# A change to a kernel

A Trainium2 kernel in Tile. Each change is traced through the code before it is run; then its result is given, and at the end why.

## The inputs

From the reference program:

~~~python
D_MODEL = 1024
BATCH = 1
SEQ = 512
DEPTH = 1
SSD_INNER = 2 * D_MODEL
SSD_HEAD_DIM = 64
SSD_HEADS = SSD_INNER // SSD_HEAD_DIM
SSD_GROUPS = 8
SSD_HEADS_PER_GROUP = SSD_HEADS // SSD_GROUPS
SSD_STATE = 128
SSD_CONV = 4
SSD_CHUNK = 128
SSD_CONV_DIM = SSD_INNER + 2 * SSD_GROUPS * SSD_STATE
SC_WIDTH = D_MODEL
SC_KERNEL = 3
N_EXPERTS = 64
TOP_K = 8
N_EXPERT_GROUPS = 8
TOPK_EXPERT_GROUPS = 4
D_EXPERT = 256
ROUTED_SCALE = 2.5
MOE_BLOCK = 128
LN_EPS = 1e-5
RMS_EPS = 1e-5
ALPHA = (2.0 * DEPTH) ** 0.25
BETA = (8.0 * DEPTH) ** -0.25
_IN_SIZES = (SSD_INNER, SSD_CONV_DIM, SSD_HEADS, SC_WIDTH, SC_WIDTH, SC_WIDTH, D_MODEL, D_MODEL)
IN_COLS = int(sum(_IN_SIZES))
IN_SPLITS = [int(v) for v in np.cumsum(_IN_SIZES)[:-1]]
DEPTH_2 = 2
N_MIXERS = 2
N_A = (DEPTH_2 + 1) // 2
N_B = DEPTH_2 // 2
A_HEADS = 16
A_QK_DIM = 64
A_V_DIM = 64
A_KV_RANK = 256
IDX_HEADS = 8
IDX_DIM = 64
TOPK_MAX = 256
A_IN = A_SPLITS[-1] + IDX_HEADS
B_HEADS = 8
B_HEAD_DIM = 64
def setup_inputs(seed=0):
    out = dict(first_inputs(seed))
    for name, value in second_inputs(seed + 1).items():
        if name != "x":
            out[name + "_2"] = value
    return out
def setup_inputs(seed=0):
    import zlib
    import numpy as np
    out = dict(_drawn_inputs(seed))
    spreads = {}
    factors = {'ssd_conv_b': 8.0,
     'ssd_D': 8.0,
     'ssd_norm_w': 3.74,
     'ada_b_2': 3.578,
     'a_kv_norm_2': 8.0,
     'b_subln_2': 8.0}
    for name, (base, spread) in spreads.items():
        noise = np.random.default_rng([zlib.crc32(name.encode()), seed]).standard_normal(out[name].shape)
        drawn = base * np.exp(spread * noise) if base else spread * noise
        out[name] = __import__('jax').numpy.asarray(drawn.astype(out[name].dtype))
    for name, factor in factors.items():
        out[name] = (out[name] * factor).astype(out[name].dtype)
    return out
~~~

## The kernel

This version passes the check below. Parts that the changes do not touch are left out, as marked.

~~~python
import math
from contextlib import ExitStack
from itertools import chain
import numpy as np
import concourse.bass as bass
import concourse.tile as tile
from concourse import mybir
F32 = mybir.dt.float32
F32R = mybir.dt.float32r
BF16 = mybir.dt.bfloat16
I32 = mybir.dt.int32
AF = mybir.ActivationFunctionType
# ... lines 13 to 15 left out
DRAM = bass.MemoryType.DRAM
D = 1024
NE = 64
T = 512
NT = 4
# ... lines 21 to 25 left out
LAM_INIT = 0.8 - 0.6 * math.exp(-0.3)
# ... lines 27 to 36 left out
def layout(x):
# ... lines 38 to 52 left out
    z, xs, B, C, dt, sb, sc, sh, ga, gb = np.split(
# ... lines 54 to 81 left out
    gu = np.concatenate([f("w_gate")[0], f("w_up")[0]], axis=2)
    o["w_gu"] = np.ascontiguousarray(
        gu.reshape(64, 2, 4, 128, 512).transpose(0, 1, 3, 2, 4)).reshape(64, 2, 128, 2048)
# ... lines 85 to 90 left out
    q, ckv, iq, ik, iw = np.split(w, [1024, 1280, 1792, 1856], axis=1)
# ... lines 92 to 118 left out
def body(tc, ins, out, stop=None, dump=None):
    nc = tc.nc
    top = ExitStack()
    V, S, G, PE = nc.vector, nc.scalar, nc.gpsimd, nc.tensor
    def pool(st, name, bufs=1, **kw):
        return st.enter_context(tc.tile_pool(name=name, bufs=bufs, reuse_waits="tile", **kw))
    def dpool(st, name):
        return st.enter_context(tc.tile_pool(name=name, bufs=1, space=DRAM))
    def dma(dst, src):
        return nc.sync.dma_start(dst, src)
    with top:
        cp = pool(top, "const")
        pp = pool(top, "psum", space=PSUM)
        dr = dpool(top, "scratch")
# ... lines 133 to 138 left out
        def nm(s):
            uid[0] += 1
            return f"{s}_{uid[0]}"
        def rsqrt(p, v, n, scale, eps):
            def tile(s, dt=F32, bufs=2):
                return p.tile([128, n], dt, name="rs_" + s, tag=f"rs_{s}{n}", bufs=bufs)
# ... lines 145 to 149 left out
            for _ in range(3):
# ... lines 151 to 161 left out
        def split(raw, hi, lo, eng=V):
            S.copy(hi, raw)
            eng.tensor_sub(lo, raw, hi.bitcast(F32))
        class W:
            def __init__(self, st, raw=3, hl=4, own=True, **kw):
                self.p = pool(st, "wts", **kw)
                self.rp = self.p if own is True else own.rp
                self.raw, self.hl = raw, hl
            def half(self, src, eng=V):
                r = self.rp.tile([128, 1024], F32, tag="raw", bufs=self.raw, name="raw")
                dma(r, src)
                hi = self.p.tile([128, 1024], F32R, tag="hi", bufs=self.hl, name="hi")
                lo = self.p.tile([128, 1024], F32R, tag="lo", bufs=self.hl, name="lo")
                split(r, hi, lo, eng)
                return hi, lo
            def get(self, src, n=KT, eng=V):
                out = [], []
                c = 2048 // n
                for a in range(2):
                    for t, o in zip(self.half(src[:, a * 1024:(a + 1) * 1024], eng), out):
                        for k in range(n // 2):
                            o.append(t[:, k * c:(k + 1) * c])
# ... lines 184 to 202 left out
        def lin_six(ws, act):
            ps = [psum() for _ in range(4)] + [psum("sm", 2) for _ in range(2)]
# ... lines 205 to 207 left out
        def bn(p, xt, st=None):
# ... lines 209 to 226 left out
        def ada_acc(p, w, j, cs, eng, bufs, n, q, ab=1):
            acc = p.tile([128, 512], F32, tag="ada_acc", bufs=ab, name="ada_acc")
            for hf in range(8 // n):
# ... lines 230 to 232 left out
                for k in range(n):
                    kk = hf * n + k
                    if eng is G:
# ... lines 236 to 239 left out
                    elif kk == 0:
                        eng.tensor_scalar(acc, r[:, k, :], cs[:, 0:1], None, op0=OP.mult)
                    else:
                        eng.scalar_tensor_tensor(acc, r[:, k, :], cs[:, kk:kk + 1], acc,
# ... lines 244 to 248 left out
        waiting = []
        def mod_sum(keep=0):
# ... lines 251 to 263 left out
            if name not in modd:
                modd[name] = dr.tile([1, 6 * D], F32, name=f"mod_{name}")
# ... lines 266 to 270 left out
        def mod_unit(p, name, w, brow, bcol, cs, plus, j, eng, n=1):
            mod_sum()
            waiting.append((p, ada_acc(p, w, j, cs, eng, 1 + 2 * n, n, G, n), name, brow, bcol, plus, j))
        class Ahead:
# ... lines 275 to 280 left out
            def step(self):
# ... lines 282 to 284 left out
                if now:
                    (name, _, brow, bcol, cs, plus, j), rs = now
                    acc = self.p.tile([128, 512], F32, tag="ada_acc", bufs=self.sums, name="ada_acc")
                for n in range(4):
                    if new:
                        tiles.append(self.load(new, n))
# ... lines 291 to 296 left out
                if now:
                    waiting.append((self.p, acc, name, brow, bcol, plus, j))
                self.now = (new, tiles) if new else None
        def mod(name, sec):
            return modd[name][:, sec * D:(sec + 1) * D]
        tok = cp.tile([128, 1 + NT], I32, name="tok")
        G.iota(tok[:, 0:1], pattern=[[0, 1]], base=T, channel_multiplier=1)
        G.iota(tok[:, 1:], pattern=[[128, NT]], base=0, channel_multiplier=1)
# ... lines 305 to 309 left out
        hst = top.enter_context(ExitStack())
# ... lines 311 to 315 left out
        wst = top.enter_context(ExitStack())
        w = W(wst, raw=3, hl=4)
        ssd = top.enter_context(ExitStack())
# ... lines 319 to 321 left out
        with ExitStack() as st:
            p = pool(st, "p0", side="right")
            E = mybir.EngineType
            st.enter_context(tc.manual_schedule(engines={E.DVE, E.Activation, E.Pool, E.PE}))
            x0 = []
            for i in range(NT):
                t = p.tile([128, D], F32, name=f"x{i}")
                dma(t, ins["x"][i * 128:(i + 1) * 128, :])
                x0.append(t)
            class Ada:
                def __init__(self, j):
                    self.j, self.raw, self.n = j, [], 0
                    for n in range(4):
                        self.raw.append(p.tile([128, 2, 512], F32, name="w_ada", bufs=8))
                        dma(self.raw[n], ins["w_ada"][j, n // 2][:, n % 2 * 2:n % 2 * 2 + 2, :])
                    self.sums = [p.tile([128, 512], F32, name="sum" + n, bufs=2) for n in "ab"]
                def part(self, n):
                    (a, b), r = self.sums, self.raw[n]
# ... lines 340 to 376 left out
            def turn_x(i):
                xn = p.tile([128, D], F32, name="xn0", bufs=2)
# ... lines 379 to 414 left out
            first_w = w.get(ins["w_in"][0], eng=G)
# ... lines 416 to 431 left out
            split(wdt, wdh, wdl)
        if stop == "h":
            return dump(locals())
        xp = pool(top, "xres", side="right")
        ma = [xp.tile([128, 2, T], F32, tag=f"x{k}", name=f"ma{k}") for k in range(NT)]
        ma = [ma[k // 2][:, k % 2, :] for k in range(KT)]
        with ssd as st:
# ... lines 439 to 452 left out
            with ExitStack() as s2:
# ... lines 454 to 482 left out
            split(dA, dAh, dAl)
# ... lines 484 to 492 left out
            ap_ = pool(st, "ada", side="right")
# ... lines 494 to 499 left out
            def conv_silu(ps, ti, dst):
# ... lines 501 to 505 left out
                th = sp.tile([128, T], F32, tag="cvt", bufs=2, name="cvt")
                S.activation(th, acc, AF.Tanh)
                V.scalar_tensor_tensor(dst, th, 1.0, acc, op0=OP.add, op1=OP.mult)
# ... lines 509 to 514 left out
            def project(g):
# ... lines 516 to 523 left out
                for a in range(2):
                    t = sp.tile([128, T], F32, tag=f"xs{a}", bufs=2, name=f"xs{a}")
                    conv_silu(lin_a(wx, a, hT), 2 * g + a, t)
                    r["x"].append(t)
                    yield
                wz = w.get(ins["w_in"][g * 3 + 2])
                Dr = r["D"] = sp.tile([128, 4], F32, tag="Dr", bufs=2, name="Dr")
# ... lines 531 to 543 left out
            def scan(g):
                r = group.pop(g)
                xs, BT, CT, Dr, gg = r["x"], r["B"], r["C"], r["D"], r["z"]
# ... lines 547 to 621 left out
                for a in range(2):
# ... lines 623 to 627 left out
                    hi = yp.tile([128, T], F32R, tag=f"ynh{kk % 8}", name="ynh")
                    lo = yp.tile([128, T], F32R, tag=f"ynl{kk % 8}", name="ynl")
                    S.activation(hi, ps, AF.Copy, scale=nrm[:, kk:kk + 1])
                    V.scalar_tensor_tensor(lo, ps, nrm[:, kk:kk + 1], hi.bitcast(F32),
                                           op0=OP.mult, op1=OP.subtract)
                    yn[0][kk], yn[1][kk] = hi, lo
            def output(half):
                act = [t[half * 8:half * 8 + 8] for t in yn]
                for mc in range(4):
                    tg, ps = [], []
                    if half:
                        wg = w.get(ins["w_in"][24 + 12 + mc])
                        for a in range(2):
# ... lines 641 to 643 left out
                            tg.append(t)
                            yield
                    wy = w.get(ins["w_ssd_out"][half * 4 + mc])
                    for a in range(2):
                        ps.append(lin_a(wy, a, act, 6, stop=False))
# ... lines 649 to 659 left out
            def run(gen, n=None):
                for _ in range(n or 1000):
# ... lines 662 to 664 left out
            def ada(eng):
                if len(units) > 12:
                    mod_unit(ap_, *units.pop(0), eng)
            run(project(0))
            for g in range(8):
# ... lines 670 to 672 left out
                for n, _ in enumerate(scan(g)):
# ... lines 674 to 677 left out
                for n, _ in enumerate(fill):
# ... lines 679 to 683 left out
        def row(p, tag, src, **kw):
            r = p.tile([128, D], F32, name=tag, tag=tag, **kw)
            load_row(r, src)
            return r
        h2d = dr.tile([T, D], F32, name="h2d")
        x1d = dr.tile([T, D], F32, name="x1d")
        Rd = dr.tile([T + 128, D], F32, name="Rd")
        Td = dr.tile([T * 64, 2], F32, name="Td")
        listst = top.enter_context(ExitStack())
        lists = pool(listst, "lists", side="right")
        mid = top.enter_context(ExitStack())
        mg = pool(mid, "merged", side="right")
        actT = ([mg.tile([128, T], F32R, name=f"ah{k}") for k in range(KT)],
                [mg.tile([128, T], F32R, name=f"al{k}") for k in range(KT)])
        adast = ExitStack()
        ap_ = pool(adast, "ada2", side="right")
        with ExitStack() as st:
# ... lines 701 to 715 left out
            pad = ap_.tile([128, 4, NE, 2], F32, name="pad")
            V.memset(pad, 0.0)
            V.tensor_copy(pad.bitcast(I32)[:, :, :, 0],
                          tok[:, 0:1][:, :, None].to_broadcast([128, 4, NE]))
# ... lines 720 to 735 left out
            order = ExitStack()
            E = mybir.EngineType
            order.enter_context(tc.manual_schedule(engines={E.DVE, E.Activation, E.Pool}))
            more = Ahead(ap_, units, 5)
            more.step()
            for ip in range(4):
                us = []
                for a in range(2):
# ... lines 744 to 756 left out
                    us.append(u)
# ... lines 758 to 761 left out
                for a in range(2):
# ... lines 763 to 765 left out
                    split(us[a], vh[i], vl[i])
            for mc in range(4):
                if mc == 3:
                    adast.close()
                    wxst = top.enter_context(ExitStack())
                    wx = W(wxst, hl=4, own=w, side="right")
                wg = next(ws)
                tg = []
                for a in range(2):
# ... lines 775 to 777 left out
                    tg.append(t)
# ... lines 779 to 792 left out
            order.close()
            first_w = [wx.get(ins["w_o"][c], n=2, eng=G) for c in range(2)]
        def token_tiles():
            return [xp.tile([128, D], F32, tag=f"x{i}", name=f"x{i}") for i in range(NT)]
        xt = token_tiles()
        for i, t in enumerate(xt):
# ... lines 799 to 801 left out
        def out_proj(src, act, i, cache, nk=KT, eng=V):
            while src is not None and len(cache) < 4:
                cache.append(w.get(src[len(cache)], n=2, eng=eng))
# ... lines 805 to 813 left out
        def residual(p, ps, i, g, alpha, acc=None):
            t = p.tile([128, D], F32, tag="rt", bufs=4, name="res")
# ... lines 816 to 820 left out
        def stats(p, src, st=None):
# ... lines 822 to 844 left out
        cnt = cp.tile([128, NE], I32, name="cnt")
# ... lines 846 to 848 left out
        with ExitStack() as st:
            p = pool(st, "o1")
            rw = p.tile([128, KT, NE], F32, tag="rt", bufs=4, name="rw")
            dma(rw, ins["router_w"])
            rwh = p.tile([128, KT, NE], F32R, name="rwh")
            rwl = p.tile([128, KT, NE], F32R, name="rwl")
            split(rw, rwh, rwl)
            rb = p.tile([128, NE], F32, name="rb")
            load_row(rb, ins["router_bias"])
            ei = p.tile([128, NE], F32, name="ei")
            G.iota(ei, pattern=[[1, NE]], base=1, channel_multiplier=0,
                   allow_small_or_imprecise_dtypes=True)
# ... lines 861 to 865 left out
            def small(name, shape=(128, NE), dt=F32, p=p, bufs=2):
                return p.tile(list(shape), dt, name=name, bufs=bufs)
            def logits(i):
                s = slice(i * 128, (i + 1) * 128)
                lg = psum("sm", 2)[:, :NE]
# ... lines 871 to 874 left out
            def choose(i, lg):
# ... lines 876 to 898 left out
                mr, sel, gate = small("mr", bufs=1), small("sel"), small("gate")
# ... lines 900 to 902 left out
                selb.append(p.tile([128, NE], BF16, name=f"selb{i}"))
                V.tensor_copy(selb[i], sel)
                gsum = small("gsum", (128, 1))
                V.tensor_tensor_reduce(gate, sg, sel, 1.0, 0.0, OP.mult, OP.add, gsum)
                V.reciprocal(gsum, gsum)
                return sel, gate, gsum
            def place(i, sel, gate, gsum):
                q = psum("sm", 2)[:, :NE]
# ... lines 911 to 916 left out
                r8, ix = small("r8", (128, 8)), small("ix", (128, 8), I32, lists, 4)
                V.max(r8, rk)
                V.tensor_scalar_add(ix, r8, -1.0)
                pl = small("pl", (128, 8, 2), F32, lists, 4)
                V.tensor_copy(pl.bitcast(I32)[:, :, 0], tok[:, i + 1:i + 2].to_broadcast([128, 8]))
                V.tensor_scalar(gate, gate, gsum, 2.5, op0=OP.mult, op1=OP.mult)
                for j in range(8):
                    jk = small("jk", bufs=1)
                    V.scalar_tensor_tensor(jk, rk, r8[:, j:j + 1], gate, op0=OP.is_equal,
                                           op1=OP.mult, accum_out=pl[:, j, 1:2])
                for j in range(8):
                    d = G.indirect_dma_start(
                        out=Td, out_offset=bass.IndirectOffsetOnAxis(ap=ix[:, j:j + 1], axis=0),
                        in_=pl[:, j, :], in_offset=None)
                    for o_ in sc:
                        tc.declare_no_dep(d.ins, o_.ins, reason="other rows")
                    sc.append(d)
            g1 = row(p, "g1", mod("m1", 2))
            l1g = row(p, "l1g", ins["ln1_g"])
            l1b = row(p, "l1b", ins["ln1_b"])
            s2 = row(p, "s2", mod("m1", 4))
            b2 = row(p, "b2", mod("m1", 3))
            cache = first_w
            def norms(i, ps):
                sm = p.tile([128, 2], F32, name="sm", bufs=2)
                t = residual(p, ps, i, g1, ALPHA, sm[:, 0:1])
                for src, a, b, dst in ((t, l1g, l1b, xt[i]), (xt[i], s2, b2, t)):
                    nb = p.tile([128, 3], F32, name="nb3", bufs=2)
                    V.tensor_scalar(nb[:, 0:1], sm[:, 0:1], -1.0 / D, None, op0=OP.mult)
                    S.activation(dst, src, AF.Square, bias=nb[:, 0:1], accum_out=nb[:, 1:2])
                    r = rsqrt(p, nb[:, 1:2], 1, 1.0 / D, LN_EPS)
                    if i < 2:
                        V.tensor_mul(nb[:, 2:3], nb[:, 0:1], r)
                        S.activation(t, src, AF.Identity, scale=r, bias=nb[:, 2:3])
                        G.tensor_mul(t, t, a)
                        r = 1.0
                    else:
                        V.scalar_tensor_tensor(t, src, nb[:, 0:1], a, op0=OP.add, op1=OP.mult)
                    V.scalar_tensor_tensor(dst, t, r, b, op0=OP.mult, op1=OP.add,
                                           accum_out=sm[:, 0:1])
                dma(h2d[i * 128:(i + 1) * 128, :], t)
                dma(x1d[i * 128:(i + 1) * 128, :], xt[i])
                return t
            with tc.manual_schedule(engines={mybir.EngineType.PE}):
                t, lg, ch = {}, {}, {}
                def product(i):
                    t[i] = norms(i, out_proj(ins["w_o"], actT, i, cache, eng=G))
                def after(i):
                    to_hT(p, t[i], i)
                    lg[i] = logits(i)
                    ch[i] = choose(i, lg[i])
                for i in range(3):
                    product(i)
                after(0)
                product(3)
                wsh = [w.get(ins[n][0], eng=G) for n in ("sh_gate", "sh_up")]
                place(0, *ch[0])
                after(1)
                psh = [psum() for _ in range(4)]
                lin_half(wsh, hT, 0, psh, (0,))
                place(1, *ch[1])
                lin_half(wsh, hT, 0, psh, (1,))
                after(2)
                lin_half(wsh, hT, 0, psh, (2,))
                place(2, *ch[2])
                lin_half(wsh, hT, 0, psh, (3,))
                after(3)
                lin_half(wsh, hT, 1, psh, (0,))
                place(3, *ch[3])
                lin_half(wsh, hT, 1, psh, (1, 2, 3))
            q = psum("sm", 2)[:, :NE]
            for j in range(NT):
                PE.matmul(q, one_b, selb[j], start=(j == 0), stop=(j == NT - 1))
            V.tensor_copy(cnt, q)
        wxst.close()
        mid.close()
        if stop == "x1":
            return dump(locals())
        moe = top.enter_context(ExitStack())
        mp = pool(moe, "moe", side="right")
# ... lines 997 to 1003 stand in the diff
                r = raws[e, a] = mp.tile([128, 2048], F32, tag="raw", bufs=7, name="raw")
                dma(r, ins["w_dn"][e] if a == 2 else ins["w_gu"][e, a])
# ... lines 1006 to 1027 stand in the diff
                a_h = p.tile([128, T], F32R, name=f"sah{m}")
                a_l = p.tile([128, T], F32R, name=f"sal{m}")
                S.activation(a_h, th, AF.Copy, scale=0.5)
                V.scalar_tensor_tensor(a_l, th, 0.5, a_h.bitcast(F32), op0=OP.mult,
                                       op1=OP.subtract)
# ... lines 1033 to 1038 stand in the diff
                for n in range(2):
                    S.copy(y[:, n * 512:(n + 1) * 512], ps[n])
                dma(Rd[i * 128:(i + 1) * 128, :], y)
# ... lines 1042 to 1066 stand in the diff
                G.indirect_dma_start(out=buf[0:n, :], out_offset=None, in_=h2d,
                                     in_offset=index(b, e, n), bounds_check=T - 1,
                                     oob_is_err=False)
            def scatter(e, b, y, n=128):
                G.indirect_dma_start(out=Rd, out_offset=index(b, e, n), in_=y[0:n, :],
                                     in_offset=None, compute_op=OP.add)
            def rows(e):
                return G.value_load(cnt[0:1, e:e + 1], min_val=0, max_val=T)
            def fewest(e, f, *a):
                n = rows(e)
                def choose(lo, hi):
                    if hi - lo == 16:
                        return f(e, 0, *a, hi)
                    mid = (lo + hi) // 2
                    with tc.If(n > mid) as c:
                        choose(mid, hi)
                    with c.Else():
                        choose(lo, mid)
                choose(0, 128)
            def first_rows(e):
                fewest(e, gather, xg[e % 3])
            def more_rows(e):
                with tc.If(rows(e) > 128):
                    gather(e, 1, xg[3 + e % 2])
            class Rows:
                hi, lo = (p.tile([128, KT, 128], F32R, name=n) for n in ("xh", "xl"))
                def __init__(self, buf, banks):
                    self.buf, self.banks = buf, banks
                def turn(self):
                    for k in range(KT):
                        PE.transpose(self.banks[k // 4][:, k % 4 * 128:(k % 4 + 1) * 128],
                                     self.buf[:, k * 128:(k + 1) * 128], ident)
                def halves(self):
                    for kh, ps in enumerate(self.banks):
                        hi, lo = (t[:, kh * 4:kh * 4 + 4].rearrange("p k t -> p (k t)")
                                  for t in (self.hi, self.lo))
                        S.copy(hi, ps)
                        V.tensor_sub(lo, ps, hi.bitcast(F32))
            def gate_up(gu, x, ps):
# ... lines 1106 to 1111 stand in the diff
                a = ea[min(b, 1)]
                S.activation(a, ps[:, :256], AF.Tanh, scale=0.5)
                V.scalar_tensor_tensor(a, a, 1.0, ps[:, :256], op0=OP.add, op1=OP.mult)
                V.scalar_tensor_tensor(a, a, tt[:, b, e, 1:2], ps[:, 256:512], op0=OP.mult,
                                       op1=OP.mult)
                return a
            def act_t(a, pt):
                for z in range(2):
                    PE.transpose(pt[:, z * 128:(z + 1) * 128], a[:, z * 128:(z + 1) * 128], ident)
            def act_halves(pt):
                hi, lo = aT
                S.activation(hi, pt[:, :256], AF.Copy, scale=0.5)
                V.scalar_tensor_tensor(lo, pt[:, :256], 0.5, hi.bitcast(F32), op0=OP.mult,
                                       op1=OP.subtract)
            def down(w, pair):
                for n, ps in enumerate(pair):
                    c = slice(n * 512, (n + 1) * 512)
                    for z in range(2):
                        s = slice(z * 128, (z + 1) * 128)
                        mm3(ps, aT[0][:, s], aT[1][:, s], w[0][z][:, c], w[1][z][:, c], z == 0, z == 1)
            def down_out(pair, y):
                for n, ps in enumerate(pair):
                    S.copy(y[:, n * 512:(n + 1) * 512], ps)
            def rows_out(x="", n=1):
                return p.tile([128, D], F32, tag="ey" + x, bufs=n, name="ey")
            def more_blocks(e, x, y, b=2):
                x.turn()
                if b == 2:
                    with tc.If(rows(e) > 384):
                        gather(e, 3, x.buf)
                x.halves()
                gate_up(gu[e], x, bank_x)
                act(bank_x, e, b)
                act_t(ea[1], bank_y)
                act_halves(bank_y)
                down(dn[e], (bank_x, bank_y))
                down_out((bank_x, bank_y), y)
                scatter(e, b, y)
                if b == 2:
# ... lines 1151 to 1158 stand in the diff
                    more_rows(e)
            xT = Rows(xg[0], [psum("tr", 2) for _ in range(2)])
            xT.turn()
            xT.halves()
            E = mybir.EngineType
            bank_g, *pair, bank_x = (psum() for _ in range(4))
            bank_t, bank_y = (psum("sm", 2) for _ in range(2))
            for t in (*pair, bank_t, bank_y):
                V.memset(t, 0.0)
            y = None
            def count(e):
                return nc.values_load(cnt[0:1, e:e + 1], min_val=0, max_val=T,
                                      engines=[E.PE, E.Activation, E.DVE, E.Pool])
            def hint(e):
                if e < NE:
                    tc.mark_branch_hint_location(f"first{e}", counts[e] > 128, [E.PE])
            counts = {0: count(0)}
            hint(0)
            for e in range(NE + 2):
                if e == NE:
                    for i in range(NT):
                        dma(ts[i], Rd[i * 128:(i + 1) * 128, :])
                if e == NE - 1:
                    spare = [mp.tile([128, 2048], F32, tag="raw", bufs=7, name="raw") for _ in range(6)]
                    for j, src in enumerate((mod("m1", 5), ins["ln2_g"], ins["ln2_b"])):
                        load_row(spare[j // 2][:, j % 2 * D:(j % 2 + 1) * D], src)
                    for i in range(NT):
                        dma(spare[4 + i // 2][:, i % 2 * D:(i % 2 + 1) * D],
                            x1d[i * 128:(i + 1) * 128, :])
                    g2, *lnr = spare[0][:, :D], spare[0][:, D:], spare[1][:, :D]
                    ts, x1 = ([spare[j + i // 2][:, i % 2 * D:(i % 2 + 1) * D] for i in range(NT)]
                              for j in (2, 4))
                    hot = spare[1][:, D:]
                if e < NE:
                    fetch(e + 1, 2)
                    fetch(e + 2, 0)
                    fetch(e + 2, 1)
                    n = counts[e]
                    if e + 1 < NE:
                        counts[e + 1] = count(e + 1)
                    gate_up(gu[e], xT, bank_g)
                if e + 3 < NE:
                    first_rows(e + 3)
                if 0 < e <= NE:
                    act_halves(bank_t)
                if e < NE:
                    halve(e, 2)
                if e == NE:
                    yl = mp.tile([128, 2048], F32, tag="raw", bufs=7, name="raw")
                    yl = [yl[:, j * D:(j + 1) * D] for j in range(2)]
                if e > 1:
                    if e < NE:
                        y = rows_out(n=2)
                        down_out(pair, y)
                        fewest(e - 2, scatter, y)
                    else:
                        for n, ps in enumerate(pair):
                            c = slice(n * 512, (n + 1) * 512)
                            V.tensor_mul(yl[e - NE][:, c], ps, g2[:, c])
                if e == NE:
                    down(dn[e - 1], pair)
                if e >= NE:
                    for i in range(e - NE, NT, 2):
                        V.tensor_mul(ts[i], ts[i], g2)
                        V.scalar_tensor_tensor(ts[i], x1[i], ALPHA, ts[i], op0=OP.mult, op1=OP.add)
                if e >= NE:
                    continue
                last = e == NE - 1
                if not last:
                    halve(e + 1, 0)
                    xT = Rows(xg[(e + 1) % 3], [psum("tr", 2) for _ in range(2)])
                    gu1 = [hl_tiles()]
                a = act(bank_g, e, 0)
                yx = rows_out("x")
                x = Rows(xg[3 + e % 2], (bank_x, bank_y))
                with tc.If(n > 128, label=f"first{e}") as c:
                    hint(e + 1)
                    x.turn()
                    with tc.If(rows(e) > 256):
                        gather(e, 2, x.buf)
                    x.halves()
                    if e:
                        down(dn[e - 1], pair)
                    gate_up(gu[e], x, bank_x)
                    if not last:
                        halve_to(gu1, e + 1, 1, 0)
                        xT.turn()
                    act(bank_x, e, 1)
                    if not last:
                        xT.halves()
                    act_t(a, bank_t)
                    act_t(ea[1], bank_y)
                    act_halves(bank_y)
                    down(dn[e], (bank_x, bank_y))
                    down_out((bank_x, bank_y), yx)
                    scatter(e, 1, yx)
                    with tc.If(n > 256):
                        more_blocks(e, x, yx)
                        if not last:
                            xT.halves()
                with c.Else():
                    hint(e + 1)
                    if not last:
                        xT.turn()
                        xT.halves()
                    if e:
                        down(dn[e - 1], pair)
                    act_t(a, bank_t)
                    if not last:
                        halve_to(gu1, e + 1, 1, 0)
                if not last:
                    gu1.append(hl_tiles())
                    halve_to(gu1, e + 1, 1, 1)
                    del raws[e + 1, 1]
                    add_halves(gu1, e + 1, 1)
                if last:
                    for j in range(2):
                        V.tensor_copy(toki[:, j:j + 1], tt.bitcast(I32)[:, 0, NE - 2 + j, 0:1])
                        V.tensor_scalar(hot[:, j * T:(j + 1) * T], tokrow, toki[:, j:j + 1], None,
# ... lines 1278 to 1283 stand in the diff
        hp = pool(hst, "hact2")
        hh_t = hp.tile([128, KT, T], F32R, name="hhi2")
        hl_t = hp.tile([128, KT, T], F32R, name="hlo2")
        hhi, hlo = ([t[:, k, :] for k in range(KT)] for t in (hh_t, hl_t))
        hT = (hhi, hlo)
        w = W(hst, raw=2, hl=8)
        def norm_rows(p, n, name=None, sc=0, sh=0, rows=None, tags=("lg", "lb"), **kw):
            if rows:
                lg, lb = rows
            else:
                lg = row(p, tags[0], ins["ln_g_2"][n:n + 1], **kw)
                lb = row(p, tags[1], ins["ln_b_2"][n:n + 1], **kw)
            if name is None:
                return lg, lb, None, None
            A, B = (hp.tile([128, KT], F32, name=nm("AB")) for _ in range(2))
            m = modc[name]
            G.tensor_mul(A, lnc[:, 0, n, :], m[:, sc * KT:(sc + 1) * KT])
            G.tensor_mul(B, lnc[:, 1, n, :], m[:, sc * KT:(sc + 1) * KT])
            G.tensor_add(B, B, m[:, sh * KT:(sh + 1) * KT])
            return lg, lb, A, B
        def finish(p, t, i, rows, bufs=4, st=None):
            lg, lb, A, B = rows
            xn = t
            if t is xt[i]:
                xn = p.tile([128, D], F32, name="xn", tag="rt", bufs=bufs)
            r, b = st or stats(p, t)
            if A is not None:
                S.activation(xn, t, AF.Identity, scale=r, bias=b)
                to_hT(p, xn, i, A, B)
                e = G if i < NT - 1 else V
                e.tensor_mul(xt[i], xn, lg)
                e.tensor_add(xt[i], xt[i], lb)
                return
            for n in range(2):
                c = slice(n * 512, (n + 1) * 512)
                S.activation(xn[:, c], t[:, c], AF.Identity, scale=r, bias=b)
                e = G if i < NT - 1 else V
                e.tensor_mul(xt[i][:, c], xn[:, c], lg[:, c])
                e.tensor_add(xt[i][:, c], xt[i][:, c], lb[:, c])
                dma(out[i * 128:(i + 1) * 128, c], xt[i][:, c])
        with ExitStack() as st:
            p = pool(st, "comb")
            rows = norm_rows(p, 4, "l0", 1, 0, lnr)
            xt = token_tiles()
            E = mybir.EngineType
            st.enter_context(tc.manual_schedule(engines={E.DVE, E.Activation, E.Pool, E.PE}))
            first_w = [w.get(ins["a_w_in"][0])]
            def total(i, ps):
                sb = p.tile([128, 2, 6], F32, name="bn_c", bufs=2)
                for n in range(2):
                    c = slice(n * 512, (n + 1) * 512)
                    for j in range(2):
                        PE.matmul(ps[n], hot[:, j * T + i * 128:j * T + (i + 1) * 128], yl[j][:, c],
                                  start=j == 0, stop=False)
                for n in range(2):
                    c = slice(n * 512, (n + 1) * 512)
                    PE.matmul(ps[n], ident, ts[i][:, c], start=False, stop=True)
                    V.bn_stats(sb[:, n, :], ps[n])
                return ps, stats(p, None, sb)
            def normed(i, ps, st):
                r, b = st
                for n in range(2):
                    S.activation(ts[i][:, n * 512:(n + 1) * 512], ps[n], AF.Identity, scale=r, bias=b)
                to_hT(p, ts[i], i, *rows[2:])
            def keep_x(i, e, j=None):
                if j is not None:
                    after = p.tile([128, 1], F32, name="after", bufs=3)
                    G.tensor_copy(after, hl_t[:, KT - 1, j * 128 + 127:j * 128 + 128].bitcast(F32))
                e.tensor_mul(xt[i], ts[i], rows[0])
                e.tensor_add(xt[i], xt[i], rows[1])
            ps = total(0, [psum("sm", 2) for _ in range(2)])
            ps1 = total(1, [psum() for _ in range(2)])
            normed(0, *ps)
            ps2 = total(2, [psum() for _ in range(2)])
            normed(1, *ps1)
            keep_x(0, G, 1)
            first = [psum() for _ in range(4)]
            ps = total(3, [psum("sm", 2) for _ in range(2)])
            lin_half(first_w, hT, 0, first, (0, 1))
            first_w.append(w.get(ins["a_w_in"][1]))
# ... lines 1364 to 1371 left out
        moe.close()
        listst.close()
# ... lines 1374 to 1395 left out
        def out_norm(w_src, l, sub, rows_src):
            with ExitStack() as st:
# ... lines 1398 to 1404 left out
        def attend(n, engines, *parts):
            with tc.manual_schedule(engines=engines):
                for u in range(2 * n + max(d for _, d in parts)):
# ... lines 1408 to 1422 left out
        with ExitStack() as att:
            with ExitStack() as st:
                for d in latest.values():
                    st.enter_context(tc.issue_after(d.ins))
# ... lines 1427 to 1432 left out
                with ExitStack() as s2:
# ... lines 1434 to 1469 left out
                    def columns():
                        for z in range(2):
# ... lines 1472 to 1479 left out
                            cT[0].append(h_)
                            cT[1].append(l_)
                        yield
                    def queries(cs):
                        for c in cs:
                            wc = w.get(ins["a_w_in"][3 + c], eng=V)
# ... lines 1486 to 1491 left out
                    def scores():
                        for i in range(1, NT):
# ... lines 1494 to 1511 left out
                            for _ in range(16):
# ... lines 1513 to 1519 left out
                    with tc.manual_schedule(engines={mybir.EngineType.PE}):
                        more = chain(latents(), queries([0, 1]), columns(), queries([2, 3]))
                        for _ in range(2):
                            next(more)
                        for _ in scores():
                            for _ in range(1):
                                next(more, None)
                        for _ in more:
                            pass
                    kT = [ap.tile([128, T], F32, tag=f"k{k}", name=f"k{k}") for k in range(KT)]
                    vv = [ap.tile([128, D], F32, tag=f"v{i}", name=f"v{i}") for i in range(NT)]
                    wk = w.get(ins["a_w_uk"][0], n=2, eng=G)
# ... lines 1532 to 1534 left out
                    wv = w.get(ins["a_w_uv"][0], n=2, eng=G)
# ... lines 1536 to 1577 left out
        def mlp(l, rows_src, units=()):
            with ExitStack() as st:
# ... lines 1580 to 1587 left out
                for qd in range(4):
                    for c in range(4):
# ... lines 1590 to 1592 left out
                        if qd == 0 and c < 3:
# ... lines 1594 to 1596 left out
                            todo = list(enumerate(lin_six(first, hT)))
                        else:
                            todo = [(c * 2 + a, None) for a in range(2)]
                        for k, ps in todo:
# ... lines 1601 to 1604 left out
                            split(r, f1[0][k], f1[1][k])
                    cache = []
                    for c in range(4):
                        cache.append(w.get(ins["mlp_w2"][l, qd * 4 + c], n=2))
# ... lines 1609 to 1613 left out
                    for i in range(NT):
# ... lines 1615 to 1617 left out
                        t = p.tile([128, D], F32, name="res", tag="rt", bufs=3)
# ... lines 1619 to 1633 left out
        with ExitStack() as att:
            with ExitStack() as st:
# ... lines 1636 to 1638 left out
                vv = [ap.tile([128, D], F32, name=f"v{i}") for i in range(NT)]
# ... lines 1640 to 1643 left out
                with ExitStack() as s2:
# ... lines 1645 to 1654 left out
                    def unit(j):
                        mod_sum(1)
                        name, wt, brow, bcol, cs, plus, _ = units[j]
                        waiting.append((q_, ada_acc(q_, wt, j, cs, V, 4, 1, G, 3), name, brow, bcol,
                                        plus, j))
                    todo = list(enumerate(lin_six([w.get(ins["b_w_in"][c]) for c in range(3)], hT)))
# ... lines 1661 to 1703 left out
                def exps(b, h):
# ... lines 1705 to 1708 left out
                    for i, c in both(b):
                        for m, P in enumerate(pq):
# ... lines 1711 to 1719 left out
                def outs(b, h):
                    PT, k = PTs.pop((b, h)), h % 4
                    if k == 0:
                        ots[b, h // 4] = ([bp.tile([128, 4, 128], F32, name="ot", bufs=4) for _ in range(2)],
                                          bp.tile([128, 2, 4], F32, name="ssq", bufs=2))
                    ot, ssq = ots[b, h // 4]
                    for a, (i, c) in enumerate(both(b)):
# ... lines 1727 to 1740 left out
                def out_turn(b, h):
                    if h % 4 == 3:
                        for a, (i, c) in enumerate(both(b)):
# ... lines 1744 to 1754 left out
def kernel(**inputs):
# ... lines 1756 to 1761 left out
    out = nc.dram_tensor("out_0", (T, D), F32, kind="ExternalOutput").ap()
# ... lines 1763 to 1765 left out
    return r.results[0]["out_0"].reshape(1, T, D)
~~~

## The check

Each version is built for the chip and then run in the instruction-level simulator with its race detector on. The run must end, and the outputs must be finite and agree with the reference within bounds. A version can fail by a data race, a semaphore race, a deadlock, NaN or inf, wrong values, a read of memory that it has not written, or a refusal by the build. The simulator fills memory that was never written with NaN and refuses most reads of bytes that still belong to an earlier tile. Tile gives a tile its slot at its first write; tiles of one tag take their slots in the order in which the code first writes them, while other ready work may be reordered; a deadlock over slots is found when the kernel is built.

## Change 1, to the kernel above

~~~diff
--- before.py
+++ after.py
@@ -997,7 +997,7 @@
         raws = {}
         ahead = []
         def fetch(e, a):
-            if e < NE:
+            if e < NE and (e, a) not in ahead:
                 ahead.append((e, a))
                 if len(ahead) > 2 and ahead[-3] in raws:
                     nc.sync.value_load(raws[ahead[-3]][0:1, 0:1].bitcast(I32))
@@ -1006,22 +1006,39 @@
         tt = mp.tile([128, 4, NE, 2], F32, name="tt")
         xg = [*xt, mp.tile([128, D], F32, name="xg")]
         G.memset(xg[4], 0.0)
-        tokrow = mp.tile([128, T], F32, name="tokrow")
-        G.iota(tokrow, pattern=[[1, T]], base=0, channel_multiplier=0,
-               allow_small_or_imprecise_dtypes=True)
         toki = mp.tile([128, 2], F32, name="toki")
+        gst = top.enter_context(ExitStack())
+        gp = pool(gst, "gate", side="right")
+        gu, dn = {}, {}
+        def hl_tiles(a=1):
+            q, x, n = (ep, "", 8) if a else (gp, "a", 4)
+            return [q.tile([128, 1024], F32R, tag=t + x, bufs=n, name=t + x) for t in ("hi", "lo")]
+        def halve_to(ts, e, a, z, eng=V):
+            split(raws[e, a][:, z * 1024:(z + 1) * 1024], *ts[z], eng)
+        def add_halves(ts, e, a):
+            for z in ts:
+                for o, t in enumerate(z):
+                    if a < 2:
+                        gu.setdefault(e, ([], []))[o].extend([t[:, 0:512], t[:, 512:1024]])
+                    else:
+                        dn.setdefault(e, ([], []))[o].append(t)
+        def halve(e, a, engs=(V, V)):
+            ts = [hl_tiles(a), hl_tiles(a)]
+            for z in range(2):
+                halve_to(ts, e, a, z, engs[z])
+            add_halves(ts, e, a)
+            del raws[e, a]
         with ExitStack() as st:
             p = pool(st, "route")
-            for e in range(2):
-                for a in range(3):
-                    if (e, a) < (1, 2):
-                        fetch(e, a)
+            for n in range(7):
+                fetch(n // 3, n % 3)
             G.dma_start(tt.rearrange("p b e t -> p b (e t)"),
                         Td.rearrange("(b s e) t -> s b (e t)", b=4, s=128))
             sh = ([], [])
+            ths = p.tile([128, D], F32, name="shy", bufs=2)
             for m in range(2):
                 pg, pu = psh[m], psh[2 + m]
-                th = p.tile([128, T], F32, name=f"sth{m}")
+                th = ths[:, m * T:(m + 1) * T]
                 S.activation(th, pg, AF.Tanh, scale=0.5)
                 V.scalar_tensor_tensor(th, th, 1.0, pg, op0=OP.add, op1=OP.mult)
                 V.tensor_mul(th, pu, th)
@@ -1033,6 +1050,8 @@
                 sh[0].append(a_h)
                 sh[1].append(a_l)
             wsd = w.get(ins["sh_down"][0], n=2)
+            halve(0, 0)
+            fetch(2, 1)
             for i in range(NT):
                 ps = out_proj(None, sh, i, [wsd], nk=2)
                 y = p.tile([128, D], F32, name="shy", bufs=2)
@@ -1042,25 +1061,7 @@
         wst.close()
         hst.close()
         with ExitStack() as st:
-            p = pool(st, "exp")
-            gu, dn = {}, {}
-            def hl_tiles():
-                return [p.tile([128, 1024], F32R, tag=t, bufs=11, name=t) for t in ("hi", "lo")]
-            def halve_to(ts, e, a, z, eng=V):
-                split(raws[e, a][:, z * 1024:(z + 1) * 1024], *ts[z], eng)
-            def add_halves(ts, e, a):
-                for z in ts:
-                    for o, t in enumerate(z):
-                        if a < 2:
-                            gu.setdefault(e, ([], []))[o].extend([t[:, 0:512], t[:, 512:1024]])
-                        else:
-                            dn.setdefault(e, ([], []))[o].append(t)
-            def halve(e, a, engs=(V, V)):
-                ts = [hl_tiles(), hl_tiles()]
-                for z in range(2):
-                    halve_to(ts, e, a, z, engs[z])
-                add_halves(ts, e, a)
-                del raws[e, a]
+            p = ep = pool(st, "exp")
             def index(b, e, n):
                 return bass.IndirectOffsetOnAxis(ap=tt.bitcast(I32)[0:n, b, e, 0:1], axis=0)
             def gather(e, b, buf, n=128):
@@ -1106,6 +1107,9 @@
                 for k in range(KT):
                     mm3(ps, x.hi[:, k, :], x.lo[:, k, :], gu[0][k], gu[1][k], k == 0, k == KT - 1)
                 return ps
+            tokrow = p.tile([128, T], F32, name="tokrow")
+            G.iota(tokrow, pattern=[[1, T]], base=0, channel_multiplier=0,
+                   allow_small_or_imprecise_dtypes=True)
             ea = [p.tile([128, 256], F32, name=f"ea{b}") for b in range(2)]
             aT = [p.tile([128, 256], F32R, name=n) for n in ("ah", "al")]
             def act(ps, e, b):
@@ -1151,8 +1155,7 @@
                     with tc.If(n > 384):
                         more_blocks(e, x, y, 3)
             st.enter_context(tc.manual_schedule())
-            for a in range(2):
-                halve(0, a)
+            halve(0, 1)
             for e in range(3):
                 first_rows(e)
                 if e < 2:
@@ -1278,6 +1281,7 @@
                                         op0=OP.is_equal)
                 if e + 2 < NE:
                     more_rows(e + 2)
+        gst.close()
         if stop == "ffn":
             return dump(locals())
         hst = top.enter_context(ExitStack())
~~~

### Trace

1. Hunks in order.
- H1: `fetch` skips a pair already in `ahead`; touches tag "raw" of `mp` (bufs=7, 8 KiB a slot).
- H2: `tokrow` leaves `mp`. New pool `gp` ("gate", right side). `hl_tiles`, `halve_to`, `add_halves`, `halve` move up; a=0 uses tags "hia"/"loa" (bufs=4) in `gp`, a≠0 uses "hi"/"lo" (bufs=8, was 11) in `ep`. Prefetch grows from 5 to 7 fetches. `th` becomes a half of `ths`, a tile named "shy", bufs=2.
- H3: `halve(0, 0)` and `fetch(2, 1)` in the route phase.
- H4: old helpers removed; `p = ep`.
- H5: `tokrow` and its iota move into "exp".
- H6: only `halve(0, 1)` before the loop.
- H7: `gst.close()` after the expert block.

2. Order of fetches. Before: (0,0),(0,1),(0,2),(1,0),(1,1), then e=0: (1,2),(2,0),(2,1). After: n=0..6 gives (0,0),(0,1),(0,2),(1,0),(1,1),(1,2),(2,0), then `fetch(2, 1)`. At e=0 the calls `fetch(1, 2)`, `fetch(2, 0)`, `fetch(2, 1)` are all in `ahead` and skip. At e=1: (2,2),(3,0),(3,1), all new. Every pair is loaded once, in the old sequence, so each `raws[e, a]` exists when halved.

3. Raw slots. Seven fetches fill seven slots. Does the eighth, (2,1), get one? `halve(0, 0)` reads raws[0,0] just before it, with `S.copy(hi, raw)` and `eng.tensor_sub(lo, raw, ...)`. It writes hia and loa tiles 0 and 1 in fresh slots and depends on the load of (0,0) and on no later load. The slot comes free within the route phase. The sync-queue DMAs that follow (stores of `y` to `Rd`) can be held until that split ends. `wsd`'s loads come earlier in the code than `fetch(2, 1)` and feed nothing the split needs, so no cycle forms.
At e=1, (2,2),(3,0),(3,1) need three slots. Freed by then: (0,1) by `halve(0, 1)`, (0,2) by `halve(0, 2)`, (1,0) by `halve(1, 0)`, (1,1) by the `halve_to` calls of e=0. Live: (1,2),(2,0),(2,1), plus three new, six of seven. From e=1 on the allocation sequence equals the old one, including the six `spare` tiles at e=63 and `yl` at e=64.

4. The `value_load` throttle. At n=2, `ahead[-3]` is (0,0); at n=6 it is (1,1); at `fetch(2, 1)` it is (1,2). Each is in `raws` and its DMA stands earlier in the code. At e=1, `ahead[-3]` is (2,0), (2,1), (2,2), all loaded and not yet deleted. No load reads unwritten bytes.

5. Tags hia/loa, four slots each. Expert e's a=0 halves are tiles 2e and 2e+1: e=0 gives 0,1; `halve(1, 0)` in trip 0 gives 2,3; `halve(2, 0)` in trip 1 gives 4,5, which need the slots of 0,1. Their readers are `gate_up(gu[0], ...)` at the top of trip 0 and inside trip 0's If, including `more_blocks`. All precede trip 1. During trip e, gu[e] and gu[e+1] hold exactly four. At trip 62, tiles 126,127 wait on gu[61], finished in trip 61. Four slots suffice.

6. Tags hi/lo, eight slots each. `halve(0, 1)`: tiles 0,1. Trip e allocates dn[e] by `halve(e, 2)` (4e+2, 4e+3), `gu1 = [hl_tiles()]` (4e+4, default a=1, so `ep`) and the appended pair (4e+5). It is enough for tile k that the tiles up to k−8 are released.
- 4e+2, 4e+3 need 4e−6, 4e−5, which is dn[e−2], last read by `down(dn[e - 1], pair)` in trip e−1's branches.
- 4e+4 needs 4e−4, first a=1 half of gu[e−1], last read in trip e−1. It is first written inside trip e's If or Else, and its slot is free before the block starts.
- 4e+5 needs 4e−3, likewise gu[e−1].
At e=2: tiles 10,11 wait on 2,3 (dn[0], read in trip 1); 12,13 wait on 4,5 (gu[1], trip 1). At e=63: 254,255 wait on dn[61], read in trip 62. The peak inside the If is gu[e] two, dn[e−1] two, dn[e] two, one new: seven of eight. No write waits on a later reader.

7. Order inside `gu[0]`. `halve(0, 0)` extends the lists with k=0..3, later `halve(0, 1)` with k=4..7, matching `gu[0][k]` against `x.hi[:, k, :]`. `ep` is looked up only at call time; the route-phase call has a=0, and the conditional expression evaluates only `(gp, "a", 4)`, so the unbound name is not touched.

8. `ths` under the name "shy". Shape [128, 1024] F32; m=0 writes columns 0:512, m=1 writes 512:1024, each first by `S.activation(th, pg, AF.Tanh, scale=0.5)`, before any read of that half. The default tag follows the name, so it shares two slots with `y`, same shape and bufs. Sequence: ths, y0, y1, y2, y3. y0 takes the second slot. y1 needs ths released; its last readers are the `a_h`/`a_l` writes, which y0's matmuls already consume. y2 waits for y0's store. No cycle, and no read of ths after y1's write.

9. Space, per partition. Expert phase: old hi/lo 2×11×4 = 88 KiB; new 2×8×4 = 64 plus hia/loa 2×4×4 = 32, total 96 KiB. `tokrow` (2 KiB) only moves, so growth is 8 KiB. Route phase: `gp` adds 32 KiB, `mp` loses 2, the two `sth` tiles (4 KiB) go: growth 26 KiB. Visible there: `w` 3×4 + 8×4 = 44, raw 56, `tt` 2, `xg` 4, `xres` 16, `gp` 32, route 8 + 8 = 16, and `hT` 32 if sized as `hact2`: about 202 KiB. The Trainium skill's page "SBUF — State Buffer" puts usable space near 208 KiB. The constant pool's tiles and the first `hT` pool are in lines left out, so the total cannot be formed in bytes. Visible in the expert phase: 96 + 56 + 2 + 4 + 16, `xh`/`xl` 8, `ea`/`aT` 4, "ey" 8, "eyx" 4, `tokrow` 2: 200 KiB, plus constants and `lists`. Both partial sums are under the limit, with a thin margin.

10. Pool lifetimes. `gp` opens on the right after `mp` and before "route"; it closes after "exp" and before `moe.close()`, so nesting holds. After the expert block the "comb" code reads `hot`, `yl`, `ts`, `lnr`, all in `mp`. Nothing in `gp` is read later.

11. `tokrow`. The iota in "exp" writes all [128, 512] before its only reader, `V.tensor_scalar(hot[...], tokrow, ...)` at e=63, still inside that pool's life. GpSimd writes SBUF here, which is legal. Its neighbours on that queue are the `tt` load and the gathers, which touch other tiles.

12. Neighbours of the moved split. On ScalarE and VectorE it stands between `wsd`'s splits and the `y` copies, SBUF to SBUF, with no PSUM operand. The removed block held definitions only and carried no waits; the removed `halve(0, 0)` reappears earlier, and `gate_up` depends on its tiles by data.

13. Weighing. No race, stale read or index fault follows from the printed lines. The riskiest new access is the write of raws[2,1] into the slot of raws[0,0], closed by `halve(0, 0)` standing directly before `fetch(2, 1)`. Next is the hi/lo ring at eight, closed by the count of seven live in step 6. The open risk is a refusal for space, possible but not shown, since the visible sums fit. The forecast is a pass.

Verdict before the run: it passes the check (chance of passing: 69 in 100).

### Result

The version passed the check. It also gave the right result on a Trainium2 chip.

## Why change 1 passed

A near version deadlocked:

~~~text
DeadlockException: Deadlock detected!
Tile hia_9035 (needed by I-9039, InstTensorCopy from kernel.py::163) is waiting for a slot of tag 'hia' (without tag= or offset=, a tile's tag is its name) of pool 'gate' (bufs=3); all of that tag's slots are held by hia_8654, hia_8656, hia_9033.
Tile raw_9722 (needed by I-9723, InstDMACopy from kernel.py::128) is waiting for a slot of tag 'raw' (without tag= or offset=, a tile's tag is its name) of pool 'moe' (bufs=8); all of that tag's slots are held by raw_8608, raw_8612, raw_8616, raw_8620, raw_8624, raw_8664, raw_9319, raw_9323.
If the tiles on a line above must be live at the same time, raise bufs= for their tag or give some of them another tag.
[cut]
~~~

From that version to this one:

~~~diff
--- before.py
+++ after.py
@@ -1002,5 +1002,5 @@
                 if len(ahead) > 2 and ahead[-3] in raws:
                     nc.sync.value_load(raws[ahead[-3]][0:1, 0:1].bitcast(I32))
-                r = raws[e, a] = mp.tile([128, 2048], F32, tag="raw", bufs=8, name="raw")
+                r = raws[e, a] = mp.tile([128, 2048], F32, tag="raw", bufs=7, name="raw")
                 dma(r, ins["w_dn"][e] if a == 2 else ins["w_gu"][e, a])
         tt = mp.tile([128, 4, NE, 2], F32, name="tt")
@@ -1012,5 +1012,5 @@
         gu, dn = {}, {}
         def hl_tiles(a=1):
-            q, x, n = (ep, "", 8) if a else (gp, "a", 3)
+            q, x, n = (ep, "", 8) if a else (gp, "a", 4)
             return [q.tile([128, 1024], F32R, tag=t + x, bufs=n, name=t + x) for t in ("hi", "lo")]
         def halve_to(ts, e, a, z, eng=V):
@@ -1031,5 +1031,5 @@
         with ExitStack() as st:
             p = pool(st, "route")
-            for n in range(8):
+            for n in range(7):
                 fetch(n // 3, n % 3)
             G.dma_start(tt.rearrange("p b e t -> p b (e t)"),
@@ -1052,5 +1052,5 @@
             wsd = w.get(ins["sh_down"][0], n=2)
             halve(0, 0)
-            fetch(2, 2)
+            fetch(2, 1)
             for i in range(NT):
                 ps = out_proj(None, sh, i, [wsd], nk=2)
@@ -1183,5 +1183,5 @@
                         dma(ts[i], Rd[i * 128:(i + 1) * 128, :])
                 if e == NE - 1:
-                    spare = [mp.tile([128, 2048], F32, tag="raw", bufs=8, name="raw") for _ in range(6)]
+                    spare = [mp.tile([128, 2048], F32, tag="raw", bufs=7, name="raw") for _ in range(6)]
                     for j, src in enumerate((mod("m1", 5), ins["ln2_g"], ins["ln2_b"])):
                         load_row(spare[j // 2][:, j % 2 * D:(j % 2 + 1) * D], src)
@@ -1208,5 +1208,5 @@
                     halve(e, 2)
                 if e == NE:
-                    yl = mp.tile([128, 2048], F32, tag="raw", bufs=8, name="raw")
+                    yl = mp.tile([128, 2048], F32, tag="raw", bufs=7, name="raw")
                     yl = [yl[:, j * D:(j + 1) * D] for j in range(2)]
                 if e > 1:
~~~

The tightest place is the new ring for the a=0 halves, kept right by the 4 in `(gp, "a", 4)`. The rule comes from the check and the message: a tile takes its slot at its first write, and tiles of one tag that are live together each need a slot. The count comes from the code. In trip e, `halve(e + 1, 0)` writes two "hia" tiles before `tc.If(n > 128, ...)`, while `gate_up(gu[e], x, bank_x)` inside that If still reads the two of `gu[e]`. Two plus two is four; "loa" counts the same.

The near version had `(gp, "a", 3)`. Its message shows hia_9035 waiting while hia_8654, hia_8656 and hia_9033 hold the slots: likely the pair from `halve(0, 0)` and the first tile of `halve(1, 0)`. The pair is freed only after the If, which likely cannot start, since `tc.manual_schedule()` keeps it behind the blocked `split`. The wait of raw_9722 likely follows: a stalled split frees no raw tile. The build found the deadlock, so no program reached a chip.

The other rings fit: "hi"/"lo" hold seven of eight inside the If, and raw holds six of seven at e=1. This version was also right on a chip.

The trace in hindsight. Step 5 decided it: `gu[e]` and `gu[e+1]` hold exactly four slots, the count that the near version broke with three. Steps 3 and 6 closed the raw and "hi"/"lo" rings. Step 13 named the raw slot and the "hi"/"lo" ring as riskiest and omitted "hia"/"loa", the ring that has no spare slot in trips 0 to 62.

Step 9 rested on left-out lines and on a guessed 32 KiB for `hT`; its sums of 202 and 200 recount correctly, and the pass settles that the space fits. Step 8 rested on the left-out body of `out_proj` for what y0's matmuls read; the build found no cycle on "shy".

To carry over. When a change splits one ring of tiles into several tags with new `bufs`, count for each tag the tiles live at once, including those written ahead for the next trip while a later `tc.If` block still reads the current ones.
